# A change to a kernel

A Trainium2 kernel in Tile. Each change is traced through the code before it is run; then its result is given, and at the end why.

## The reference

~~~python
import numpy as np
def setup_inputs():
    batch, m, k, n = 16, 512, 1024, 768
    return {
        "x": np.random.randn(batch, m, k).astype(np.float32),
        "weight": np.random.randn(k, n).astype(np.float32),
        "gamma": np.ones(n, dtype=np.float32),
        "beta": np.zeros(n, dtype=np.float32),
        "eps": np.float32(1e-5),
    }
def reference(x: np.ndarray, weight: np.ndarray, gamma: np.ndarray,
              beta: np.ndarray, eps: float) -> np.ndarray:
    y = np.matmul(x, weight)
    mean = np.mean(y, axis=(0, 1), keepdims=True)
    var = np.var(y, axis=(0, 1), keepdims=True)
    y_norm = (y - mean) / np.sqrt(var + eps)
    return (gamma * y_norm + beta).astype(np.float32)
import numpy as _np_drawn
_drawn = setup_inputs
def setup_inputs():
    _np_drawn.random.seed(243028848)
    return _drawn()
~~~

## The kernel

This version passes the check below.

~~~python
from contextlib import ExitStack
import concourse.bass as bass
import concourse.tile as tile
from concourse import bass_utils, mybir
from concourse.masks import make_identity
from concourse._compat import with_exitstack
@with_exitstack
def kernel_body(
    ctx: ExitStack,
    tc: tile.TileContext,
    x: bass.AP,
    weight: bass.AP,
    gamma: bass.AP,
    beta: bass.AP,
    eps: float,
    out: bass.AP,
):
    nc = tc.nc
    f32 = mybir.dt.float32
    bf16 = mybir.dt.bfloat16
    B, M0, K = x.shape
    Kw, N = weight.shape
    assert K == Kw
    M = B * M0
    P = 128
    assert K % P == 0 and N % P == 0
    K_T = K // P
    N_T = N // P
    M_CHUNK = 512
    M_SUB = M_CHUNK // P
    assert M % M_CHUNK == 0
    M_T = M // M_CHUNK
    x_flat = x.flatten_outer_dims()
    out_flat = out.flatten_outer_dims()
    singles = ctx.enter_context(tc.tile_pool(name="singles", bufs=1))
    xpool = ctx.enter_context(tc.tile_pool(name="xpool", bufs=2))
    xbpool = ctx.enter_context(tc.tile_pool(name="xbpool", bufs=2))
    xtpool = ctx.enter_context(tc.tile_pool(name="xtpool", bufs=2))
    ystore = ctx.enter_context(tc.tile_pool(name="ystore", bufs=1))
    onorm = ctx.enter_context(tc.tile_pool(name="onorm", bufs=3))
    opool = ctx.enter_context(tc.tile_pool(name="opool", bufs=3))
    tpsum = ctx.enter_context(tc.tile_pool(name="tpsum", bufs=2, space=bass.MemoryType.PSUM))
    ypsum = ctx.enter_context(tc.tile_pool(name="ypsum", bufs=4, space=bass.MemoryType.PSUM))
    opsumpool = ctx.enter_context(tc.tile_pool(name="opsum", bufs=2, space=bass.MemoryType.PSUM))
    w_tmp = singles.tile([P, K_T, N], f32)
    nc.sync.dma_start(w_tmp, weight.rearrange("(ko ki) n -> ki ko n", ki=P))
    w_sb = singles.tile([P, K_T, N], bf16)
    nc.vector.tensor_copy(w_sb, w_tmp)
    ident = singles.tile([P, P], bf16)
    make_identity(nc, ident)
    yT_sb = ystore.tile([P, N_T, M], bf16)
    stats_sb = singles.tile([P, N_T, M_T, 6], f32)
    for mt in range(M_T):
        m0 = mt * M_CHUNK
        x_sb = xpool.tile([P, M_SUB, K], f32, tag="x")
        nc.sync.dma_start(x_sb, x_flat[m0:m0 + M_CHUNK].rearrange("(ms mi) k -> mi ms k", mi=P))
        x_bf = xbpool.tile([P, M_SUB, K], bf16, tag="xb")
        nc.scalar.copy(x_bf, x_sb)
        xT_sb = xtpool.tile([P, K_T, M_CHUNK], bf16, tag="xt")
        for kt in range(K_T):
            psum_t = tpsum.tile([P, M_SUB, P], bf16, tag="t")
            for ms in range(M_SUB):
                nc.tensor.transpose(
                    psum_t[:, ms, :],
                    x_bf[:, ms, kt * P:(kt + 1) * P],
                    ident,
                )
            nc.scalar.copy(xT_sb[:, kt, :], psum_t)
        for nt in range(N_T):
            py = ypsum.tile([P, M_CHUNK], f32, tag="y")
            for kt in range(K_T):
                nc.tensor.matmul(
                    py,
                    w_sb[:, kt, nt * P:(nt + 1) * P],
                    xT_sb[:, kt, :],
                    start=(kt == 0),
                    stop=(kt == K_T - 1),
                )
            nc.vector.bn_stats(stats_sb[:, nt, mt, :], py)
            nc.vector.tensor_copy(yT_sb[:, nt, m0:m0 + M_CHUNK], py)
    mv_sb = singles.tile([P, N_T, 2], f32)
    for nt in range(N_T):
        nc.vector.bn_aggr(mv_sb[:, nt, :], stats_sb[:, nt, :, :])
    mean = mv_sb[:, :, 0]
    var = mv_sb[:, :, 1]
    gamma_sb = singles.tile([P, N_T], f32)
    beta_sb = singles.tile([P, N_T], f32)
    for nt in range(N_T):
        nc.sync.dma_start(gamma_sb[:, nt:nt + 1], gamma[nt * P:(nt + 1) * P, None])
        nc.sync.dma_start(beta_sb[:, nt:nt + 1], beta[nt * P:(nt + 1) * P, None])
    scale_sb = singles.tile([P, N_T], f32)
    shift_sb = singles.tile([P, N_T], f32)
    tmp = singles.tile([P, N_T], f32)
    eps_sb = singles.tile([P, 1], f32)
    nc.vector.memset(eps_sb, float(eps))
    nc.scalar.activation(tmp, var, mybir.ActivationFunctionType.Sqrt, bias=eps_sb, scale=1.0)
    nc.vector.reciprocal(scale_sb, tmp)
    nc.vector.tensor_mul(scale_sb, scale_sb, gamma_sb)
    nc.vector.tensor_mul(tmp, mean, scale_sb)
    nc.vector.tensor_sub(shift_sb, beta_sb, tmp)
    for mt in range(M_T):
        m0 = mt * M_CHUNK
        for nt in range(N_T):
            yn = onorm.tile([P, M_CHUNK], bf16, tag="yn")
            nc.scalar.activation(
                yn, yT_sb[:, nt, m0:m0 + M_CHUNK],
                mybir.ActivationFunctionType.Identity,
                bias=shift_sb[:, nt:nt + 1],
                scale=scale_sb[:, nt:nt + 1],
            )
            opsum = opsumpool.tile([P, M_SUB, P], bf16, tag="op")
            for ms in range(M_SUB):
                nc.tensor.transpose(opsum[:, ms, :], yn[:, ms * P:(ms + 1) * P], ident)
            o_sb = opool.tile([P, M_SUB, P], f32, tag="o")
            nc.vector.tensor_copy(o_sb, opsum)
            nc.sync.dma_start(
                out_flat[m0:m0 + M_CHUNK, nt * P:(nt + 1) * P].rearrange("(ms mi) n -> mi ms n", mi=P),
                o_sb,
            )
_INS = ['x', 'weight', 'gamma', 'beta', 'eps']
_OUTS = [((16, 512, 768), 'float32')]
_NUMBERS = {'eps': 9.999999747378752e-06}
def kernel(**inputs):
    import numpy as _np
    import concourse.bacc as _bacc
    import concourse.tile as _tile
    from concourse import mybir as _mybir
    from concourse.bass_utils import run_bass_kernel_spmd as _run
    nc = _bacc.Bacc("TRN2", target_bir_lowering=False, num_devices=1)
    arrays, args = {}, []
    for name in _INS:
        if name in _NUMBERS:
            args.append(_NUMBERS[name])
            continue
        a = _np.ascontiguousarray(inputs[name])
        if a.dtype.kind in "iu":
            a = a.astype(_np.int64)
        arrays[f"in_{name}_dram"] = a
        args.append(nc.dram_tensor(f"in_{name}_dram", a.shape, _mybir.dt.from_np(a.dtype), kind="ExternalInput").ap())
    for i, (shape, dtype) in enumerate(_OUTS):
        dt = _mybir.dt.from_np(_np.dtype(dtype))
        args.append(nc.dram_tensor(f"out_{i}_dram", shape, dt, kind="ExternalOutput").ap())
    with _tile.TileContext(nc) as tc:
        kernel_body(tc, *args)
    r = _run(nc, [arrays], core_ids=[0])
    got = tuple(r.results[0][f"out_{i}_dram"] for i in range(len(_OUTS)))
    return got[0]
~~~

## The check

Each version is built for the chip and then run in the instruction-level simulator with its race detector on. The run must end, and the outputs must be finite and agree with the reference within bounds. A version can fail by a data race, a semaphore race, a deadlock, NaN or inf, wrong values, a read of memory that it has not written, or a refusal by the build. The simulator fills memory that was never written with NaN and refuses most reads of bytes that still belong to an earlier tile. Tile gives a tile its slot at its first write; tiles of one tag take their slots in the order in which the code first writes them, while other ready work may be reordered; a deadlock over slots is found when the kernel is built.

## Change 1, to the kernel above

~~~diff
--- before.py
+++ after.py
@@ -18,105 +18,220 @@
     nc = tc.nc
     f32 = mybir.dt.float32
     bf16 = mybir.dt.bfloat16
+    AF = mybir.ActivationFunctionType
+    ALU = mybir.AluOpType
     B, M0, K = x.shape
     Kw, N = weight.shape
     assert K == Kw
     M = B * M0
     P = 128
-    assert K % P == 0 and N % P == 0
-    K_T = K // P
-    N_T = N // P
-    M_CHUNK = 512
-    M_SUB = M_CHUNK // P
-    assert M % M_CHUNK == 0
-    M_T = M // M_CHUNK
+    NT = N // P
+    KQ = K // 4
+    KT = K // P
+    CH = 512
+    C = M // CH
+    QR = 256
+    QT = QR // 32
+    QU = QT // 2
+    UP = 2
+    QPC = CH // QR
+    EARLY = 5
+    STAGE = 3
+    GA = 3
     x_flat = x.flatten_outer_dims()
     out_flat = out.flatten_outer_dims()
     singles = ctx.enter_context(tc.tile_pool(name="singles", bufs=1))
-    xpool = ctx.enter_context(tc.tile_pool(name="xpool", bufs=2))
+    stage = ctx.enter_context(tc.tile_pool(name="stage", bufs=STAGE))
     xbpool = ctx.enter_context(tc.tile_pool(name="xbpool", bufs=2))
-    xtpool = ctx.enter_context(tc.tile_pool(name="xtpool", bufs=2))
-    ystore = ctx.enter_context(tc.tile_pool(name="ystore", bufs=1))
-    onorm = ctx.enter_context(tc.tile_pool(name="onorm", bufs=3))
-    opool = ctx.enter_context(tc.tile_pool(name="opool", bufs=3))
-    tpsum = ctx.enter_context(tc.tile_pool(name="tpsum", bufs=2, space=bass.MemoryType.PSUM))
-    ypsum = ctx.enter_context(tc.tile_pool(name="ypsum", bufs=4, space=bass.MemoryType.PSUM))
-    opsumpool = ctx.enter_context(tc.tile_pool(name="opsum", bufs=2, space=bass.MemoryType.PSUM))
-    w_tmp = singles.tile([P, K_T, N], f32)
-    nc.sync.dma_start(w_tmp, weight.rearrange("(ko ki) n -> ki ko n", ki=P))
-    w_sb = singles.tile([P, K_T, N], bf16)
-    nc.vector.tensor_copy(w_sb, w_tmp)
+    xtpool = ctx.enter_context(tc.tile_pool(name="xtpool", bufs=C - EARLY))
+    ypool = ctx.enter_context(tc.tile_pool(name="ypool", bufs=(GA * C + (NT - GA) * EARLY) + 6))
+    ypsum = ctx.enter_context(tc.tile_pool(name="ypsum", bufs=5, space=bass.MemoryType.PSUM))
+    opsum = ctx.enter_context(tc.tile_pool(name="opsum", bufs=3, space=bass.MemoryType.PSUM))
+    last = {}
+    def seq(bi):
+        ins = bi.ins
+        prev = last.get(ins.engine)
+        if prev is not None:
+            tc.add_manual_dep(
+                ins, prev,
+                mybir.DependencyInfo(mybir.DependencyClass.NoSync, mybir.DependencyReason.DATA),
+                reason="order",
+            )
+        last[ins.engine] = ins.name
+        return bi
     ident = singles.tile([P, P], bf16)
     make_identity(nc, ident)
-    yT_sb = ystore.tile([P, N_T, M], bf16)
-    stats_sb = singles.tile([P, N_T, M_T, 6], f32)
-    for mt in range(M_T):
-        m0 = mt * M_CHUNK
-        x_sb = xpool.tile([P, M_SUB, K], f32, tag="x")
-        nc.sync.dma_start(x_sb, x_flat[m0:m0 + M_CHUNK].rearrange("(ms mi) k -> mi ms k", mi=P))
-        x_bf = xbpool.tile([P, M_SUB, K], bf16, tag="xb")
-        nc.scalar.copy(x_bf, x_sb)
-        xT_sb = xtpool.tile([P, K_T, M_CHUNK], bf16, tag="xt")
-        for kt in range(K_T):
-            psum_t = tpsum.tile([P, M_SUB, P], bf16, tag="t")
-            for ms in range(M_SUB):
-                nc.tensor.transpose(
-                    psum_t[:, ms, :],
-                    x_bf[:, ms, kt * P:(kt + 1) * P],
-                    ident,
-                )
-            nc.scalar.copy(xT_sb[:, kt, :], psum_t)
-        for nt in range(N_T):
-            py = ypsum.tile([P, M_CHUNK], f32, tag="y")
-            for kt in range(K_T):
-                nc.tensor.matmul(
-                    py,
-                    w_sb[:, kt, nt * P:(nt + 1) * P],
-                    xT_sb[:, kt, :],
-                    start=(kt == 0),
-                    stop=(kt == K_T - 1),
-                )
-            nc.vector.bn_stats(stats_sb[:, nt, mt, :], py)
-            nc.vector.tensor_copy(yT_sb[:, nt, m0:m0 + M_CHUNK], py)
-    mv_sb = singles.tile([P, N_T, 2], f32)
-    for nt in range(N_T):
-        nc.vector.bn_aggr(mv_sb[:, nt, :], stats_sb[:, nt, :, :])
-    mean = mv_sb[:, :, 0]
-    var = mv_sb[:, :, 1]
-    gamma_sb = singles.tile([P, N_T], f32)
-    beta_sb = singles.tile([P, N_T], f32)
-    for nt in range(N_T):
-        nc.sync.dma_start(gamma_sb[:, nt:nt + 1], gamma[nt * P:(nt + 1) * P, None])
-        nc.sync.dma_start(beta_sb[:, nt:nt + 1], beta[nt * P:(nt + 1) * P, None])
-    scale_sb = singles.tile([P, N_T], f32)
-    shift_sb = singles.tile([P, N_T], f32)
-    tmp = singles.tile([P, N_T], f32)
     eps_sb = singles.tile([P, 1], f32)
-    nc.vector.memset(eps_sb, float(eps))
-    nc.scalar.activation(tmp, var, mybir.ActivationFunctionType.Sqrt, bias=eps_sb, scale=1.0)
-    nc.vector.reciprocal(scale_sb, tmp)
-    nc.vector.tensor_mul(scale_sb, scale_sb, gamma_sb)
-    nc.vector.tensor_mul(tmp, mean, scale_sb)
-    nc.vector.tensor_sub(shift_sb, beta_sb, tmp)
-    for mt in range(M_T):
-        m0 = mt * M_CHUNK
-        for nt in range(N_T):
-            yn = onorm.tile([P, M_CHUNK], bf16, tag="yn")
-            nc.scalar.activation(
-                yn, yT_sb[:, nt, m0:m0 + M_CHUNK],
-                mybir.ActivationFunctionType.Identity,
-                bias=shift_sb[:, nt:nt + 1],
-                scale=scale_sb[:, nt:nt + 1],
-            )
-            opsum = opsumpool.tile([P, M_SUB, P], bf16, tag="op")
-            for ms in range(M_SUB):
-                nc.tensor.transpose(opsum[:, ms, :], yn[:, ms * P:(ms + 1) * P], ident)
-            o_sb = opool.tile([P, M_SUB, P], f32, tag="o")
-            nc.vector.tensor_copy(o_sb, opsum)
-            nc.sync.dma_start(
-                out_flat[m0:m0 + M_CHUNK, nt * P:(nt + 1) * P].rearrange("(ms mi) n -> mi ms n", mi=P),
-                o_sb,
-            )
+    nc.gpsimd.memset(eps_sb, float(eps))
+    w_sb = singles.tile([P, KT, N], bf16)
+    stats = singles.tile([P, NT, C, 6], f32)
+    mv = singles.tile([P, NT, 2], f32)
+    gamma_sb = singles.tile([P, NT], f32)
+    beta_sb = singles.tile([P, NT], f32)
+    std = singles.tile([P, NT], f32)
+    scale = singles.tile([P, NT], f32)
+    tmp = singles.tile([P, NT], f32)
+    shift = singles.tile([P, NT], f32)
+    warm = singles.tile([P, 1], f32)
+    for nt in range(NT):
+        nc.gpsimd.dma_start(gamma_sb[:, nt:nt + 1], gamma[nt * P:(nt + 1) * P, None])
+        nc.gpsimd.dma_start(beta_sb[:, nt:nt + 1], beta[nt * P:(nt + 1) * P, None])
+    seq(nc.scalar.activation(warm, eps_sb, AF.Sqrt))
+    xs, xb, xT, py, y, ops, ost, wst = {}, {}, {}, {}, {}, {}, {}, {}
+    def load_w(part):
+        n0 = part * P
+        w_st = stage.tile([P, KT, P], f32, tag="st")
+        wst[part] = w_st
+        for i in range(4):
+            eng = nc.sync if i < 2 else nc.scalar
+            seq(eng.dma_start(
+                w_st[32 * i:32 * i + 32],
+                weight[KQ * i:KQ * (i + 1), n0:n0 + P].rearrange("(jj c) n -> c jj n", c=32),
+            ))
+    def cast_w(part):
+        n0 = part * P
+        seq(nc.vector.tensor_copy(w_sb[:, :, n0:n0 + P], wst.pop(part)))
+    def load_x(q):
+        x_st = stage.tile([P, QT, KQ], f32, tag="st")
+        xs[q] = x_st
+        rows = x_flat[q * QR:(q + 1) * QR].rearrange("(t r) k -> r t k", r=32)
+        for i in range(4):
+            eng = nc.sync if i < 2 else nc.scalar
+            seq(eng.dma_start(x_st[32 * i:32 * i + 32], rows[:, :, KQ * i:KQ * (i + 1)]))
+    def cast_x(q, part):
+        x_bf = xbpool.tile([P, UP, KQ, 2], bf16, tag="xb")
+        xb[q, part] = x_bf
+        seq(nc.scalar.copy(
+            x_bf.rearrange("p u k h -> p h u k"),
+            xs[q].rearrange("p (h u) k -> p h u k", h=2)[:, :, part * UP:(part + 1) * UP, :],
+        ))
+    def turn_x(q, part):
+        c, half = divmod(q, QPC)
+        if half == 0 and part == 0:
+            xT_sb = xtpool.tile([P, KT, CH], bf16, tag="xT")
+            xT[c] = xT_sb
+        src = xb.pop((q, part)).rearrange("p u k h -> p (u k h)").bitcast(f32)
+        src = src.rearrange("p (u jj c) -> p u jj c", u=UP, c=32)
+        dst = xT[c].rearrange("p jj m -> p (jj m)").bitcast(f32)
+        dst = dst.rearrange("p (jj q u r) -> p q u jj r", jj=KT, q=QPC, r=32)
+        seq(nc.vector.transpose(dst[:, half, part * UP:(part + 1) * UP], src))
+    def mm(nt, c):
+        y_ps = ypsum.tile([P, CH], f32, tag="y")
+        py[nt, c] = y_ps
+        for jj in range(KT):
+            seq(nc.tensor.matmul(
+                y_ps, w_sb[:, jj, nt * P:(nt + 1) * P], xT[c][:, jj, :],
+                start=(jj == 0), stop=(jj == KT - 1),
+            ))
+    def bn(nt, c):
+        seq(nc.vector.bn_stats(stats[:, nt, c, :], py[nt, c]))
+    def keep(nt, c):
+        y_sb = ypool.tile([P, CH], bf16, tag="y")
+        y[nt, c] = y_sb
+        seq(nc.scalar.copy(y_sb, py.pop((nt, c))))
+    def finish(nts):
+        a, b = nts[0], nts[-1] + 1
+        for nt in nts:
+            seq(nc.vector.bn_aggr(mv[:, nt, :], stats[:, nt, :, :]))
+        seq(nc.scalar.activation(std[:, a:b], mv[:, a:b, 1], AF.Sqrt, bias=eps_sb, scale=1.0))
+        seq(nc.vector.reciprocal(scale[:, a:b], std[:, a:b]))
+        seq(nc.vector.tensor_mul(scale[:, a:b], scale[:, a:b], gamma_sb[:, a:b]))
+        seq(nc.vector.tensor_mul(tmp[:, a:b], mv[:, a:b, 0], scale[:, a:b]))
+        seq(nc.vector.tensor_sub(shift[:, a:b], beta_sb[:, a:b], tmp[:, a:b]))
+    def norm(nt, c):
+        seq(nc.vector.tensor_scalar(
+            y[nt, c], y[nt, c], scale[:, nt:nt + 1], shift[:, nt:nt + 1],
+            op0=ALU.mult, op1=ALU.add,
+        ))
+    def turn_y(key, nts, m0, tiles):
+        o_ps = opsum.tile([P, tiles, len(nts), P], bf16, tag="o")
+        ops[key] = o_ps
+        for s in range(tiles):
+            c, i = divmod(m0 // P + s, CH // P)
+            half, h = divmod(i, 2)
+            for a, nt in enumerate(nts):
+                cols = y[nt, c][:, half * QR:(half + 1) * QR].rearrange("p (m h) -> p h m", h=2)[:, h]
+                seq(nc.tensor.transpose(o_ps[:, s, a, :], cols, ident))
+    def out_copy(key, part, parts, eng):
+        src = ops.pop((key, part))
+        if part == 0:
+            o_sb = stage.tile([P, parts] + list(src.shape[1:]), f32, tag="st")
+            ost[key] = o_sb
+        if eng == "act":
+            seq(nc.scalar.copy(ost[key][:, part], src))
+        else:
+            seq(nc.vector.tensor_copy(ost[key][:, part], src))
+    def store(key, nts, m0, tiles):
+        n0, n1 = nts[0] * P, (nts[-1] + 1) * P
+        seq(nc.sync.dma_start(
+            out_flat[m0:m0 + tiles * P, n0:n1].rearrange("(s p) n -> p s n", p=P),
+            ost.pop(key).rearrange("p q s a n -> p (q s) (a n)"),
+        ))
+    events = []
+    def at(t, fn, *args):
+        events.append((t, len(events), fn, args))
+    W_US, Q_US, MM_US = 1.0, 2.7, 1.75
+    t = 0.0
+    arrive = {}
+    order = [("w", 0), ("w", 1), ("w", 2), ("x", 0), ("x", 1), ("w", 3), ("w", 4), ("w", 5)]
+    order += [("x", q) for q in range(2, C * QPC)]
+    freed = []
+    for j, (kind, n) in enumerate(order):
+        issue = t - 3.0
+        if j >= STAGE:
+            issue = max(issue, freed[j - STAGE] + 0.01)
+        if kind == "w":
+            at(issue, load_w, n)
+            t += W_US
+            at(t + 2.2, cast_w, n)
+            freed.append(t + 2.2)
+        else:
+            at(issue, load_x, n)
+            t += Q_US
+            for part in range(QU // UP):
+                at(t + 2.5 + 1.1 * part, cast_x, n, part)
+                at(t + 3.7 + 1.1 * part, turn_x, n, part)
+                freed.append(t + 2.5 + 1.1 * part) if part == QU // UP - 1 else None
+            arrive[n] = t + 6.0
+    pe = 0.0
+    def unit(nt, c, span):
+        nonlocal pe
+        pe = max(pe, arrive[c * QPC + QPC - 1])
+        at(pe, mm, nt, c)
+        at(pe + 1.9, bn, nt, c)
+        at(pe + 2.7, keep, nt, c)
+        pe += span
+    count = [0]
+    def outputs(nts, t0, step, tiles, parts):
+        rows = tiles * parts * P
+        for b in range(M // rows):
+            m0 = b * rows
+            tb = t0 + step * b
+            for c in range(m0 // CH, (m0 + rows) // CH):
+                for nt in nts:
+                    at(tb - 1.2, norm, nt, c)
+            key = (nts[0], b)
+            for part in range(parts):
+                ti = tb + step / parts * part
+                at(ti, turn_y, (key, part), nts, m0 + part * tiles * P, tiles)
+                eng = "act" if count[0] % 2 == 0 else "dve"
+                count[0] += 1
+                at(ti + 0.9, out_copy, key, part, parts, eng)
+            at(tb + step + 1.2, store, key, nts, m0, tiles * parts)
+    for c in range(C):
+        for nt in range(NT if c < EARLY else GA):
+            unit(nt, c, MM_US)
+    ga = list(range(GA))
+    at(pe + 1.9, finish, ga)
+    outputs(ga, pe + 6.0, 2.24, 2, 2)
+    for nt in range(GA, NT):
+        for c in range(EARLY, C):
+            unit(nt, c, MM_US + (1.3 if nt == GA else 0.45))
+        at(pe + 1.9, finish, [nt])
+        outputs([nt], pe + 7.0, 3.1 if nt < NT - 1 else 1.0, 8, 1)
+    events.sort(key=lambda e: e[:2])
+    for _, _, fn, args in events:
+        fn(*args)
 _INS = ['x', 'weight', 'gamma', 'beta', 'eps']
 _OUTS = [((16, 512, 768), 'float32')]
 _NUMBERS = {'eps': 9.999999747378752e-06}
~~~

### Trace

1. The diff in order.
 - Constants: K quarters `KQ=256`, `KT=8`, `C=16` chunks, `QR=256`, `QT=8`, `QU=4`.
 - Pools: tag "st" (3 slots, shared by weights, x and outputs), "xb" (2), "xT" (11), "y" in SBUF (69), PSUM "y" (5) and "o" (3).
 - `seq`: NoSync edges that chain each engine's instructions.
 - Singles, `gamma_sb`, `beta_sb`, `eps_sb` and a `warm` Sqrt.
 - `load_*`, `cast_*`, `turn_x`: quarter loads, pair packing, 32x32 transposes.
 - `mm`, `bn`, `keep`, `finish`, `norm`, `turn_y`, `out_copy`, `store`.
 - A timed event list, sorted, that fixes the code order.

2. Space per partition. xT: 11 x 8192 = 90112. y: 69 x 1024 = 70656. st: the largest tile is x, 8x256x4 = 8192, so 24576. xb: 2 x 2048 = 4096. Singles: w_sb 12288, stats 2304, ident 256, the rest a few hundred bytes. The total is about 204.6 thousand bytes against 212992 (the Trainium skill's SBUF page: about 208 KiB usable), a margin near 8 KB. PSUM: 5 + 3 = 8 banks; "o" tiles are 2x3x128x2 = 1536 B or 8x128x2 = 2048 B, one bank each.

3. Does the contraction order agree between w and x? Weight partition 32i+c, slot jj holds k = 256i+32jj+c ("(jj c) n -> c jj n"). x stage partition 32i+r holds row 32t+r, columns 256i onward. The 32x32 transpose keeps quadrant i and puts c on the partition: 32i+c, jj. Both name the same k, and the eight jj cover 1024.

4. Row order. `cast_x` writes [p,h,u,k] into a tile laid out [u,k,h], so each 4-byte word pairs row 32u+r (h=0) with row 128+32u+r (h=1). `src` is [p,2,8,32] and `dst[:, half, part*2:...]` is [p,2,8,32]: the shapes match (u = 2048/(8x2x32) = 4). bf16 column = 256*half + 2*(32u+r) + h. `turn_y` takes "(m h)" at h inside half, giving row 256*half+128h+m, with `half, h = divmod(i, 2)`. Tile i=3 is half 1, h 1, rows 384..511. Correct. A word could be a NaN pattern only if the high bf16 were inf or NaN, which randn does not give.

5. Does the DVE transpose fit? 4-byte elements, both operands in SBUF, free sizes in multiples of 32. The Trainium skill gives the DVE transpose as 32x32 blocks, which is what is wanted here; it does not say how many free dimensions the builder accepts.

6. Is a weight slice written before its matmul? The last weight, w5, has t=11.4 and its cast at 13.6. The first `mm` is at `arrive[1]` = 8.4+6.0 = 14.4, after `turn_x(1,1)` at 13.2. For a middle chunk and the last, arrive (T+6.0) follows the last turn (T+4.8). No read precedes its write.

7. "st" slots, since a chained order can deadlock. Issues: w0 -3, w1 -2, w2 -1, x0 3.21, x1 4.21, w3 5.4, w4 9.31, w5 12.01, x2 11.61. So x2 is coded before w5. At 11.61 the live tiles are x1 (last cast 12.0), w4 (12.6) and w3, whose `cast_w` is at 11.6. Does x2 have a slot? Tile allocates from a pool of free slots, so it takes w3's, released by an earlier-coded instruction. A strict rotation would instead hand it x1's slot, whose cast sits later on ACT behind x2's own scalar DMA, a cycle; allocation from a free pool does not do that. w5 at 12.01 then takes x1's slot, x3 at 12.61 takes w4's, x4 at 13.8 takes w5's. In steady state issue is 0.01 after the cast of the third load before.

8. "xb": casts of x0 at 8.2, 9.3, turns at 9.4, 10.5; x1 casts at 10.9, 12.0. Each third cast follows the first turn in code. "xT": `xT[11]` is first written at 68.1+3.7 = 71.8; `mm(5,0)` is near 23.2. `xT[15]` at 93.4 needs `mm(5,4)`, near 65.2. Eleven slots hold chunks 5 to 15 for the late passes.

9. PSUM "y": mm at pe, keep at pe+2.7, spans at least 1.75, so two tiles are live of five. PSUM "o": turn at ti, copy at ti+0.9; the shortest spacing is 1.0, so it drains.

10. SBUF "y": 48 + 15 = 63 kept by the first pass's end, six spare. With pe0 that end, late keeps for nt=3 come at pe0+2.7+3.05j; group outputs release three tiles per 2.24 from about pe0+7.1. By j=2 (8.8) three are already released. Afterwards 33 late tiles reuse 48 releases. No shortage.

11. "st" during outputs. Loads end near 88 and casts near 96, while the first pass ends near 124.65, so the tag is free. Group a: write tb+0.9, store tb+3.44, next write tb+3.14: two live. nt=3 starts at pe0+40.55 and writes 41.45, with only b=15 of the group live. nt=5: step 1.0, write +0.9, store +2.2: two live; its first write at 89.85 meets only nt=4's last tile (store 90.75). Three slots suffice.

12. Statistics. The last `bn` is at pe+0.15 and the last keep at pe+0.95, before `finish` at pe+1.9. `norm` at tb-1.2 = pe+4.8 or later. `finish` writes only columns a:b. In-place `norm` covers exactly its input; its two pointer scalars are both fp32. gamma and beta are loaded by gpsimd DMA without a cast, and Tile waits for them.

13. `seq` passes the later instruction and the earlier one's name, the direction of a later one depending on an earlier one. Every data and slot dependency found points backward in code, so the chains add no cycle. Sync and scalar DMA waits follow the same order.

14. PE transposes read step-2 bf16 columns and write contiguous bf16 runs of 128, each 256 B aligned, where the Trainium skill's PSUM page puts each element at its own address. `out_copy` builds [P,parts,tiles,a,P]; `store` flattens to [P,4,384] or [P,8,128], equal to the DRAM view.

15. Weighing: no fault found. The riskiest access is the x2 load into "st", coded ahead of w5 at 11.61; `cast_w` of w3 at 11.6 gives it a slot. What remains uncertain is the builder's acceptance of the multi-dimensional transpose. A pass is forecast.

Verdict before the run: it passes the check (chance of passing: 82 in 100).

### Result

The version passed the check.

## Why change 1 passed

A near version deadlocked:

~~~text
DeadlockException: Deadlock detected!
Tile x_st_141 (needed by I-142, InstDMACopy from kernel.py::99) is waiting for a slot of tag 'st' of pool 'stage' (bufs=3); all of that tag's slots are held by w_st_136, x_st_111, x_st_126.
If the tiles on a line above must be live at the same time, raise bufs= for their tag or give some of them another tag.
  line 251, in kernel: with _tile.TileContext(nc) as tc:
~~~

From that version to this one:

~~~diff
--- before.py
+++ after.py
@@ -37,9 +37,10 @@
     QPC = CH // QR
     EARLY = 5
+    STAGE = 3
     GA = 3
     x_flat = x.flatten_outer_dims()
     out_flat = out.flatten_outer_dims()
     singles = ctx.enter_context(tc.tile_pool(name="singles", bufs=1))
-    stage = ctx.enter_context(tc.tile_pool(name="stage", bufs=3))
+    stage = ctx.enter_context(tc.tile_pool(name="stage", bufs=STAGE))
     xbpool = ctx.enter_context(tc.tile_pool(name="xbpool", bufs=2))
     xtpool = ctx.enter_context(tc.tile_pool(name="xtpool", bufs=C - EARLY))
@@ -175,15 +176,21 @@
     order = [("w", 0), ("w", 1), ("w", 2), ("x", 0), ("x", 1), ("w", 3), ("w", 4), ("w", 5)]
     order += [("x", q) for q in range(2, C * QPC)]
-    for kind, n in order:
+    freed = []
+    for j, (kind, n) in enumerate(order):
+        issue = t - 3.0
+        if j >= STAGE:
+            issue = max(issue, freed[j - STAGE] + 0.01)
         if kind == "w":
-            at(t, load_w, n)
+            at(issue, load_w, n)
             t += W_US
             at(t + 2.2, cast_w, n)
+            freed.append(t + 2.2)
         else:
-            at(t - 3.0, load_x, n)
+            at(issue, load_x, n)
             t += Q_US
             for part in range(QU // UP):
                 at(t + 2.5 + 1.1 * part, cast_x, n, part)
                 at(t + 3.7 + 1.1 * part, turn_x, n, part)
+                freed.append(t + 2.5 + 1.1 * part) if part == QU // UP - 1 else None
             arrive[n] = t + 6.0
     pe = 0.0
~~~

The fragile place is tag "st". Its three slots are shared by weight and x tiles, each filled by DMAs on both sync and scalar, while x tiles are released by `cast_x` on the scalar engine. `seq` chains each engine in code order, so a load coded before the `cast_x` that frees its slot cannot finish.

The near version did that. `at(t - 3.0, load_x, n)` put x2 at 8.4, right after w3's load at 8.4. The holders named, `w_st_136, x_st_111, x_st_126`, are likely w3, x0 and x1, and `x_st_141` likely x2. x0's last cast is at 9.3, behind x2's scalar DMAs. w3's cast at 11.6 sits on the vector engine behind `turn_x` of x0, which needs that same cast. No slot could come free.

Here `issue = max(issue, freed[j - STAGE] + 0.01)` codes each load after the last cast of the load three places earlier. The x2 load moves to 11.61, when seven loads precede it and five tiles (w0, w1, w2, x0, w3) have had their last cast coded, so two are live. w5 at 12.01 again meets two. In steady state the bound is about t-1.8, later than t-3.0, so it governs every x load there. The rule comes from the code's chain and the deadlock message.

On a chip. No chip run of this version is shown, and a pass in the simulator leaves that open.

The trace in hindsight. Step 7 decided it; its issue times recount correctly, and it names the right cycle (an x load ahead of the cast that frees it on ACT).

Step 9 is false in "the shortest spacing is 1.0": the first group's last turns are at pe0+39.6 and pe0+40.72, and nt=3's first is at pe0+40.55, so the gaps are 0.95 and 0.17. With copies at 40.5, 41.45 and 41.62 at most two of the three banks are live, so its conclusion stands.

The result settles, for build and simulator, step 5's doubt about the multi-dimensional transpose, step 13's reading of the manual edge's direction, and step 7's allocation from free slots. Strict rotation was not run.

To carry over. When a change chains each engine's instructions and lets loads share a slot tag, list for every load which tiles have had their last read coded before it; a load issued on the engine that also frees the slot must be coded after that freeing read.
